# A change to a kernel

A Trainium2 kernel in Tile. Each change is traced through the code before it is run; then its result is given, and at the end why.

## The inputs

From the reference program:

~~~python
D_MODEL = 1024
BATCH = 1
SEQ = 256
DEPTH = 1
CONV_CH = 512
CONV_KERNEL = 31
ATTN_HEADS = 4
ATTN_HEAD_DIM = 64
ATTN_V_DIM = 2 * ATTN_HEAD_DIM
ATTN_WIDTH = ATTN_HEADS * ATTN_V_DIM
MIX_WIDTH = CONV_CH + ATTN_WIDTH
IN_COLS = 2 * CONV_CH + 3 * ATTN_WIDTH
N_EXPERTS = 32
TOP_K = 4
D_FF = D_MODEL
SWIGLU_LIMIT = 7.0
SWIGLU_ALPHA = 1.702
Q_BLOCK = 128
ROW_BLOCK = 256
N_MOD = 6
EPS = 1e-5
kernel_name = "hymba_conformer_diffattn_moe_adaln"
_drawn_inputs = setup_inputs
def setup_inputs(seed: int = 0) -> dict:
    key = jax.random.key(seed)
    ks = jax.random.split(key, 24)
    L, D, E = DEPTH, D_MODEL, N_EXPERTS
    n = lambda k, shape, s: jax.random.normal(k, shape, jnp.float32) * s
    return {
        "x": n(ks[0], (BATCH, SEQ, D), 1.0),
        "c": n(ks[1], (BATCH, D), 1.0),
        "w_ada": n(ks[2], (L, D, N_MOD * D), 0.5 * D ** -0.5),
        "b_ada": n(ks[3], (L, N_MOD * D), 0.02),
        "norm1_g": 1.0 + n(ks[4], (L, D), 0.02),
        "w_in": n(ks[5], (L, D, IN_COLS), D ** -0.5),
        "q_norm_g": 1.0 + n(ks[6], (L, ATTN_HEAD_DIM), 0.02),
        "k_norm_g": 1.0 + n(ks[7], (L, ATTN_HEAD_DIM), 0.02),
        "lambda_q1": n(ks[8], (L, ATTN_HEAD_DIM), 0.1),
        "lambda_k1": n(ks[9], (L, ATTN_HEAD_DIM), 0.1),
        "lambda_q2": n(ks[10], (L, ATTN_HEAD_DIM), 0.1),
        "lambda_k2": n(ks[11], (L, ATTN_HEAD_DIM), 0.1),
        "subln_g": 1.0 + n(ks[12], (L, ATTN_V_DIM), 0.02),
        "conv_w": n(ks[13], (L, CONV_KERNEL, CONV_CH), CONV_KERNEL ** -0.5),
        "conv_b": n(ks[14], (L, CONV_CH), 0.02),
        "conv_ln_g": 1.0 + n(ks[15], (L, CONV_CH), 0.02),
        "conv_ln_b": n(ks[16], (L, CONV_CH), 0.02),
        "w_out": n(ks[17], (L, MIX_WIDTH, D), MIX_WIDTH ** -0.5),
        "norm2_g": 1.0 + n(ks[18], (L, D), 0.02),
        "w_router": n(ks[19], (L, D, E), D ** -0.5),
        "b_router": n(ks[20], (L, E), 0.01),
        "w_gate_up": n(ks[21], (L, E, D, 2 * D_FF), D ** -0.5),
        "b_gate_up": n(ks[22], (L, E, 2 * D_FF), 0.02),
        "w_down": n(ks[23], (L, E, D_FF, D), D_FF ** -0.5),
        "b_down": n(jax.random.fold_in(key, 99), (L, E, D), 0.02),
    }
def setup_inputs(seed=0):
    import zlib
    import numpy as np
    out = dict(_drawn_inputs(seed))
    spreads = {}
    factors = {'norm1_g': 6.111,
     'q_norm_g': 8.0,
     'k_norm_g': 8.0,
     'lambda_q1': 3.524,
     'lambda_k1': 8.0,
     'lambda_q2': 8.0,
     'subln_g': 7.83,
     'conv_b': 8.0,
     'conv_ln_g': 8.0,
     'conv_ln_b': 8.0,
     'norm2_g': 3.878,
     'b_router': 4.593,
     'b_gate_up': 8.0,
     'b_down': 8.0}
    for name, (base, spread) in spreads.items():
        noise = np.random.default_rng([zlib.crc32(name.encode()), seed]).standard_normal(out[name].shape)
        drawn = base * np.exp(spread * noise) if base else spread * noise
        out[name] = __import__('jax').numpy.asarray(drawn.astype(out[name].dtype))
    for name, factor in factors.items():
        out[name] = (out[name] * factor).astype(out[name].dtype)
    return out
~~~

## The kernel

This version passes the check below. Parts that the changes do not touch are left out, as marked.

~~~python
import concourse.bass as bass
import concourse.tile as tile
from concourse import mybir
F32 = mybir.dt.float32
BF = mybir.dt.bfloat16
I32 = mybir.dt.int32
AF = mybir.ActivationFunctionType
OP = mybir.AluOpType
AX = mybir.AxisListType
ET = mybir.EngineType
PSUM = bass.MemoryType.PSUM
T = 256
NT = 2
KD = 8
NE = 32
EPS = 1e-5
LAM0 = 0.2
SLOPES = [2.0 ** (-2 * (h + 1)) for h in range(4)]
PC = {}
_n = 0
for _name, _w in (("c", 8), ("n1", 8), ("n2", 8), ("bada", 48), ("cw", 124), ("cb", 4), ("lg", 4), ("lb", 4),
                  ("qg", 1), ("kg", 1), ("sg", 1), ("lam", 256), ("br", 32), ("wr", 256)):
    PC[_name] = (_n, _n + _w)
    _n += _w
NPAR = _n
def hybrid_layer(tc, xT_d, par_d, ada_d, win_d, wout_d, bgu_d, bdn_d, wgu_d, wdn_d, out_d):
    nc = tc.nc
    V, A, G, TE = nc.vector, nc.scalar, nc.gpsimd, nc.tensor
    opened = []
    def pool(**kw):
        p = tc.tile_pool(reuse_waits="tile", **kw)
        r = p.__enter__()
        opened.append((r, p))
        return r
    def close(r):
# ... lines 36 to 42 stand in the diff
    nc.sync.dma_start(par, par_d)
    xT = cp.tile([128, KD, T], F32, name="xT")
    for i in range(2):
        nc.sync.dma_start(xT[:, 4 * i:4 * i + 4], xT_d[:, 4 * i:4 * i + 4])
    def pc(name, i=None, j=None):
        a, b = PC[name]
# ... lines 49 to 113 stand in the diff
        y = t.bitcast(F32)
        for i in range(3):
            V.tensor_tensor(u, y, y, OP.mult)
            between()
            V.scalar_tensor_tensor(u, u, -0.5, m, op0=OP.mult, op1=OP.mult)
            between()
            V.scalar_tensor_tensor(r if i == 2 else y, u, 1.5, y, op0=OP.add, op1=OP.mult)
            between()
        return r
    order = tc.manual_schedule(engines={ET.PE, ET.DVE, ET.Activation, ET.SP, ET.Pool})
    order.__enter__()
    zero = mid.tile([128, 512], BF, name="zero")
    V.memset(zero, 0.0)
    identf = cp.tile([128, 128], F32, name="identf")
    V.tensor_scalar(identf, dgrid, 0.0, None, op0=OP.is_equal)
# ... lines 129 to 134 stand in the diff
        TE.matmul(pcr[i % 2], zero[:, 0:128], zero, start=True, stop=True)
    cs = mid.tile([128, KD], F32, name="cs")
    A.activation(cs, pc("c"), AF.Sigmoid)
    V.tensor_mul(cs, cs, pc("c"))
    crow = cp.tile([128, 1024], F32, name="crow")
    for h in range(2):
# ... lines 141 to 146 stand in the diff
            w = ADA[s, q][:, i * 1024:i * 1024 + 1024]
            V.scalar_tensor_tensor(w, w, 1.0, crow, op0=OP.mult, op1=OP.mult,
                                   accum_out=modT[:, s, 2 * q + i:2 * q + i + 1])
        if 1 not in halves:
            return
        m = modT[:, s, 2 * q:2 * q + 2]
        V.tensor_add(m, m, pc("bada", 8 * s + 2 * q, 8 * s + 2 * q + 2))
# ... lines 154 to 173 stand in the diff
                A.activation(hT[:, k], hT[:, k], AF.Identity, scale=a1[:, k:k + 1], bias=modT[:, 0, k:k + 1])
# ... lines 175 to 284 stand in the diff
        if t == 0:
            SQ[w] = mid.tile([128, NT, 8], F32, name=f"sq{w}")
        sq = early.tile([128, 512], F32, name="sqq")
        A.activation(sq, PQ[w, t], AF.Square)
        V.tensor_reduce(SQ[w][:, t], sq.rearrange("p (g i) -> p g i", i=64), axis=AX.X, op=OP.add)
    def head_norm(w):
        r = rms_scale(SQ[w].rearrange("p a b -> p (a b)"), 64, 16, f"q{w}")
        for t in range(NT):
            qn = early.tile([128, 8, 64], F32, name="qn", bufs=2)
            V.tensor_mul(qn, PQ[w, t].rearrange("p (g i) -> p g i", i=64),
                         r[:, 8 * t:8 * t + 8, None].to_broadcast([128, 8, 64]))
            PQ[w, t] = qn
    def head_turn(w, t):
        qn = PQ[w, t]
        tp = ps_s.tile([128, 4, 128], F32, name="pt", bufs=2)
# ... lines 300 to 347 stand in the diff
    def head_out(i, **kw):
        sq = early.tile([128, 4, 128], F32, name="sqq")
        A.activation(sq, PO[i], AF.Square)
        ss = mid.tile([128, 4], F32, name="sso", bufs=2)
        V.tensor_reduce(ss, sq, axis=AX.X, op=OP.add)
        ro = rms_scale(ss, 128, 4, f"o{i}", **kw)
        V.tensor_mul(osb[:, 4 * i:4 * i + 4], PO[i], ro[:, :, None].to_broadcast([128, 4, 128]))
    def head_mix(h):
        pt = ps_s.tile([128, NT, 128], F32, name="pt", bufs=2)
        for t in range(NT):
# ... lines 358 to 447 stand in the diff
            o = (k % 2) * 1024 + d * 128
            TE.matmul(po4[d // 2][:, d % 2], WO[i][k // 2][:, o:o + 128], mixT[:, 4 * i + k],
                      start=first and k == 0 and d % 2 == 0, stop=last and k == 3, skip_group_check=True)
# ... lines 451 to 472 stand in the diff
    rv = rms_scale(vs, 1, NT, "c")
    for d in range(2, 5):
        out_proj(d, 1, (2, 3))
    rbc = ps_s.tile([128, T], F32, name="pt", bufs=2)
    for t in range(NT):
        TE.transpose(rbc[:, t * 128:t * 128 + 128], rv[:, t:t + 1].to_broadcast([128, 128]), identf)
# ... lines 479 to 503 stand in the diff
        counter[0] += 1
        return pl.tile([128, 2048], F32, name="w")
    def wchunk(src):
        t = wtile()
        nc.sync.dma_start(t, src)
# ... lines 509 to 516 stand in the diff
    G.memset(ones1, 1.0)
    def residual(d):
        V.scalar_tensor_tensor(x2[:, d], po4[d // 2][:, d % 2], modT[:, 2, d:d + 1], xT[:, d],
                               op0=OP.mult, op1=OP.add)
        S2[d] = late.tile([128, T], F32, name="s2", bufs=2)
        A.activation(S2[d] if d else s2all, x2[:, d], AF.Square)
        if 0 < d < 7:
            G.tensor_tensor(s2all, s2all, S2[d], OP.add)
    def route(d):
        for t in range(NT):
            ts = slice(t * 128, t * 128 + 128)
            TE.matmul(pl[:, t], x2[:, d, ts], wr[:, d], start=d == 0 and t == 0, stop=d == KD - 1,
                      skip_group_check=True)
    def squares(s2, first):
        for t in range(NT):
            TE.matmul(ss2[:, t:t + 1], s2[:, t * 128:t * 128 + 128], ones1, start=first and t == 0, stop=not first,
                      skip_group_check=True)
    def turn_x(t, q):
        px = ps_s.tile([128, 4, 128], F32, name="pt", bufs=2)
        for i in range(4):
# ... lines 537 to 550 stand in the diff
        if d in (6, 7):
            turn_x(d - 6, 0)
    squares(s2all, True)
    route(KD - 1)
    squares(S2[7], False)
    for t in range(NT):
        turn_x(t, 1)
    warm = ps_s.tile([128, 512], F32, name="pt", bufs=2)
    for i in range(8):
        TE.matmul(warm, zero[:, 0:128], zero, start=True, stop=True)
    r2 = rms_scale(ss2, 1024, NT, "2")
    L = cp.tile([128, NT, NE], F32, name="L")
    m8 = cp.tile([128, NT, 8], F32, name="m8")
    mk = cp.tile([128, NT, NE], F32, name="mk")
    eq = mid.tile([128, NT, NE], F32, name="eq")
    need = mid.tile([128, NT], F32, name="need")
    cum = mid.tile([128, NT, NE], F32, name="cum")
    ge = cp.tile([128, NT, NE], F32, name="ge")
    nmx = cp.tile([128, NT], F32, name="nmx")
    gs = cp.tile([128, NT], F32, name="gs")
    mkb = mid.tile([128, NT, NE], BF, name="mkb")
    for t in range(NT):
        V.scalar_tensor_tensor(L[:, t], pl[:, t], r2[:, t:t + 1], rbias, op0=OP.mult, op1=OP.add)
    for t in range(NT):
        V.max(m8[:, t], L[:, t])
    fourth = m8[:, :, 3:4].to_broadcast([128, NT, NE])
    V.tensor_tensor(eq, L, fourth, OP.is_equal)
    V.tensor_tensor(mk, L, fourth, OP.is_gt)
    V.tensor_reduce(need, mk, axis=AX.X, op=OP.add, negate=True)
    for t in range(NT):
        V.tensor_tensor_scan(cum[:, t], eq[:, t], eq[:, t], 0.0, op0=OP.add, op1=OP.max)
    V.tensor_scalar(need, need, 4.0, None, op0=OP.add)
    for t in range(NT):
        V.scalar_tensor_tensor(eq[:, t], cum[:, t], need[:, t:t + 1], eq[:, t], op0=OP.is_le, op1=OP.mult)
    V.tensor_add(mkb, mk, eq)
    pp = ps_s.tile([128, 3, NE], F32, name="pt", bufs=2)
    TE.matmul(pp[:, 0], before, mkb[:, 0], start=True, stop=True)
    TE.matmul(pp[:, 1], onesb, mkb[:, 0], start=True, stop=False)
    TE.matmul(pp[:, 1], before, mkb[:, 1], start=False, stop=True)
    TE.matmul(pp[:, 2], onesb, mkb[:, 0], start=True, stop=False)
    TE.matmul(pp[:, 2], onesb, mkb[:, 1], start=False, stop=True)
    warm = ps_s.tile([128, 512], F32, name="pt", bufs=2)
    for i in range(6):
        TE.matmul(warm, zero[:, 0:128], zero, start=True, stop=True)
    V.tensor_add(mk, mk, eq)
    pos = cp.tile([128, NT, NE], F32, name="pos")
# ... lines 597 to 603 stand in the diff
        if k % 2:
            A.activation(dst, src, AF.Identity, scale=a2[:, k:k + 1], bias=sh2[:, k:k + 1])
        else:
            V.tensor_scalar(dst, src, a2[:, k:k + 1], sh2[:, k:k + 1], op0=OP.mult, op1=OP.add)
    def hots(es, name, weight):
        hot = wk.tile([128, NT, 2, 64], F32, name=name)
        for t in range(NT):
            for i, e in enumerate(es):
                V.tensor_scalar(hot[:, t, i], iota[:, 0:64], pos[:, t, e:e + 1], weight(t, e),
                                op0=OP.is_equal, op1=OP.mult)
        return hot.rearrange("p a b c -> p a (b c)")
    def gate_hots(es):
        return hots(es, "hotg", lambda t, e: ge[:, t, e:e + 1])
    def prep_hot(p):
        PP[p] = hots((2 * p, 2 * p + 1), "hot", lambda t, e: r2[:, t:t + 1])
        XG[p] = wk.tile([128, KD, 128], F32, name="xg", bufs=2)
    def gather(p, q, tag="misc"):
        px = ps_e.tile([128, 4, 128], F32, name=tag)
        for i in range(4):
            k = 4 * q + i
            for t in range(NT):
                TE.matmul(px[:, i], xtok[:, t, k * 128:k * 128 + 128], PP[p][:, t], start=t == 0, stop=t == NT - 1)
        return px
    def gathered(p, q, px):
        for i in range(4):
            affine(XG[p][:, 4 * q + i], px[:, i], 4 * q + i)
    def prep_s(p, hot, tag="pg"):
        px = ps_e.tile([128, NT, 128], F32, name=tag)
        for t in range(NT):
            TE.transpose(px[:, t], hot[:, t], identf)
        S[p] = wk.tile([128, NT, 128], F32, name="s", bufs=2)
        A.activation(S[p], px, AF.Copy)
    def scatter(p):
        for d in range(KD):
            TE.matmul(Y[d // 2][:, d % 2], O[p][:, d * 128:d * 128 + 128], S[p].rearrange("p a b -> p (a b)"),
                      start=False, stop=False, skip_group_check=True)
    def scatter_one(d):
        TE.matmul(Y[d // 2][:, d % 2], O[NE // 2 - 1][0:64, d * 128:d * 128 + 128],
                  S[NE // 2 - 1].rearrange("p a b -> p (a b)")[0:64], start=False, stop=False, skip_group_check=True)
    def bias(e, g, tag=None):
        P = ps_e.tile([128, 512], F32, name=tag or ("pg", "pu")[g])
        for n in range(2):
            o = g * 1024 + n * 512
            TE.matmul(P[64 * n:64 * n + 64], ehot[:, e:e + 1].to_broadcast([96, 64]), b3[:, o:o + 512],
                      start=True, stop=False)
        return P
    def gate_up(P, xg, W, between=None):
        for k in range(KD):
            if between:
                between(k)
            for n in range(2):
                o = (k % 2) * 1024 + n * 512
                TE.matmul(P[64 * n:64 * n + 64], xg[:, k], W[k // 2][:, o:o + 512], start=False, stop=k == KD - 1)
        return P
    def act_g(P, sg=None):
        gp = wk.tile([128, 512], F32, name="gp")
        V.tensor_scalar(gp, P, 7.0, None, op0=OP.min)
        if sg is None:
            sg = wk.tile([128, 512], F32, name="sg")
        A.activation(sg, gp, AF.Sigmoid, scale=1.702)
        V.tensor_mul(sg, gp, sg)
        return sg
    def act_u(P, sg, out=None):
        y = wk.tile([128, 512], F32, name="gp")
        V.tensor_scalar(y, P, -7.0, 7.0, op0=OP.max, op1=OP.min)
        out = y if out is None else out
        V.scalar_tensor_tensor(out, y, 1.0, sg, op0=OP.add, op1=OP.mult)
        return out
    def turn(y, yT=None):
        px = ps_e.tile([128, 4, 128], F32, name="pu")
        for j in range(4):
            TE.transpose(px[:, j], y[:, j * 128:j * 128 + 128], identf)
        if yT is None:
            yT = wk.tile([128, 4, 128], F32, name="yT")
        A.activation(yT[:, 0:2], px[:, 0:2], AF.Copy)
        V.tensor_copy(yT[:, 2:4], px[:, 2:4])
        return yT
    def down_part(W, f, n):
        if W is LAST:
# ... lines 683 to 685 left out
    def down(yT, W):
        P = ps_e.tile([128, 512], F32, name="pd")
        for f in range(8):
            for n in range(2):
                half, j = divmod(f, 4)
# ... lines 691 to 693 left out
    def extra_hot(e, b):
        hot = wk.tile([128, NT, 64], F32, name="hx")
        for t in range(NT):
            V.tensor_scalar(hot[:, t], iota[:, 64 * b:64 * b + 64], pos[:, t, e:e + 1], r2[:, t:t + 1],
                            op0=OP.is_equal, op1=OP.mult)
        return hot
    def extra_gate(e, b, W, hot):
        xg = more2.rearrange("p (k s) -> p k s", k=KD)
        for q, tag in enumerate(("misc", "pd")):
# ... lines 703 to 710 left out
        for t in range(NT):
            V.tensor_scalar(hg[:, t], iota[:, None, 64 * b:64 * b + 64].to_broadcast([128, 2, 64]),
                            pos[:, t, e:e + 1], ge[:, t, e:e + 1], op0=OP.is_equal, op1=OP.mult)
        act_g(gate_up(bias(e, 0), xg, W), more3)
        px = ps_e.tile([128, NT, 128], F32, name="misc")
        for t in range(NT):
            TE.transpose(px[:, t], more1[:, t * 128:t * 128 + 128], identf)
        A.activation(more1.rearrange("p (a b) -> p a b", a=NT), px, AF.Copy)
    def extra_up(e, W):
        xg = more2.rearrange("p (k s) -> p k s", k=KD)
        act_u(gate_up(bias(e, 1, "pg"), xg, W), more3, more3)
    def extra_down(W):
        P = down(turn(more3, more2.rearrange("p (a b) -> p a b", a=4)), W)
        V.tensor_copy(more2[0:64], P[0:64])
        A.activation(more2[64:128], P[64:128], AF.Copy)
        for d in range(KD):
            hs = slice(d // 4 * 64, d // 4 * 64 + 64)
            TE.matmul(Y[d // 2][:, d % 2], more2[hs, (d % 4) * 128:(d % 4) * 128 + 128], more1[hs],
                      start=False, stop=False, skip_group_check=True)
# ... lines 730 to 737 left out
    def expert_weights(e, again=False):
# ... lines 739 to 741 left out
        for n in range(2):
            for g in range(2):
# ... lines 744 to 747 left out
                LAST.append(t)
        return gu, LAST
    close(late)
    close(ps_s)
    close(mid)
    wk = pool(name="work", bufs=1, side="left")
    ps_y = pool(name="ps_y", bufs=1, space=PSUM, side="left")
    ps_e = pool(name="ps_e", bufs=1, space=PSUM, side="right")
# ... lines 756 to 763 left out
    PG = bias(0, 0)
    V.tensor_reduce(counts[:, NE:NE + 1], counts[:, :NE], axis=AX.X, op=OP.max)
    V.tensor_scalar(counts[:, NE + 1:], counts[:, NE - 1:NE], 64.0, counts[:, NE:NE + 1], op0=OP.add, op1=OP.max)
    V.tensor_copy(cnt, counts)
    V.tensor_scalar(nmx, m8[:, :, 0], -1.0, None, op0=OP.mult)
    for t in range(NT):
        A.activation(ge[:, t], L[:, t], AF.Exp, bias=nmx[:, t:t + 1])
    V.tensor_mul(ge, ge, mk)
    V.tensor_reduce(gs, ge, axis=AX.X, op=OP.add)
    V.reciprocal(gs, gs)
    V.tensor_mul(ge, ge, gs[:, :, None].to_broadcast([128, NT, NE]))
# ... lines 775 to 777 left out
    def turn_gates(k):
        if k == 6:
            pgt = ps_e.tile([128, T], F32, name="pu")
            for t in range(NT):
                TE.transpose(pgt[0:32, t * 128:t * 128 + 128], ge[:, t], identf)
            V.tensor_copy(gT, pgt[0:32])
    for e in range(NE):
        p, i = divmod(e, 2)
        W, D = expert_weights(e)
        xg = XG[p][:, :, 64 * i:64 * i + 64]
        hx = extra_hot(e, 1)
        sg = act_g(gate_up(PG, xg, W[0:4], None if e else turn_gates))
# ... lines 790 to 814 left out
        if e == 0:
            for d in range(KD):
                TE.matmul(Y[d // 2][:, d % 2], bdn[:, d * 128:d * 128 + 128], gT, start=d % 2 == 0, stop=False,
                          skip_group_check=True)
        if last:
            break
        PG = bias(e + 1, 0)
# ... lines 822 to 859 left out
    with tc.If(late_n > 128):
        for j in range(4):
            TE.matmul(Y[j].rearrange("p a b -> p (a b)"), nil[:, 0:128], nil, start=True, stop=False,
                      skip_group_check=True)
# ... lines 864 to 866 left out
    with tc.If(most_n > 128):
        for e in range(NE):
            n = count(e, every)
            with tc.If(n > 128):
                W, D = expert_weights(e, True)
# ... lines 872 to 880 left out
def kernel(**inputs):
# ... lines 882 to 916 left out
    args = [nc.dram_tensor(k, v.shape, mybir.dt.from_np(v.dtype), kind="ExternalInput").ap()
            for k, v in arrays.items()]
    args.append(nc.dram_tensor("out_0_dram", (128, 8, 256), F32, kind="ExternalOutput").ap())
# ... lines 920 to 924 left out
~~~

## The check

Each version is built for the chip and then run in the instruction-level simulator with its race detector on. The run must end, and the outputs must be finite and agree with the reference within bounds. A version can fail by a data race, a semaphore race, a deadlock, NaN or inf, wrong values, a read of memory that it has not written, or a refusal by the build. The simulator fills memory that was never written with NaN and refuses most reads of bytes that still belong to an earlier tile. Tile gives a tile its slot at its first write; tiles of one tag take their slots in the order in which the code first writes them, while other ready work may be reordered; a deadlock over slots is found when the kernel is built.

## Change 1, to the kernel above

~~~diff
--- before.py
+++ after.py
@@ -36,7 +36,8 @@
         i = [j for j, (a, _) in enumerate(opened) if a is r][0]
         opened.pop(i)[1].__exit__(None, None, None)
     cp = pool(name="keep", bufs=1, side="left")
-    ringA = pool(name="ringA", bufs=12, side="left")
+    ringA = pool(name="ringA", bufs=8, side="left")
+    ringW = pool(name="ringW", bufs=4, side="left")
     mid = pool(name="mid", bufs=1, side="left")
     early = pool(name="early", bufs=1, side="right")
     par = mid.tile([128, NPAR], F32, name="par")
@@ -49,65 +50,52 @@
         if i is None:
             return par[:, a:b]
         return par[:, a + i:a + (i + 1 if j is None else j)]
-    def chunk(src):
-        t = ringA.tile([128, 2048], F32, name="w")
+    def chunk(src, pl=ringA):
+        t = pl.tile([128, 2048], F32, name="w")
         nc.sync.dma_start(t, src)
         return t
     ADA, WI, WO = {}, {}, {}
-    def mod_product(i):
-        w = ADA[5, i // 2][:, i % 2 * 1024:i % 2 * 1024 + 1024]
-        G.tensor_mul(w, w, crow)
-    def mod_sum(i):
-        w = ADA[5, i // 2][:, i % 2 * 1024:i % 2 * 1024 + 1024]
-        A.activation(w, w, AF.Copy, accum_out=modT[:, 5, i:i + 1])
     def load_ada(s, q):
         ADA[s, q] = chunk(ada_d[s, q])
     pad = early.tile([128, 4, T + 30], F32, name="pad")
     acc = early.tile([128, 4, T], F32, name="acc")
     mean512 = early.tile([128, 128], F32, name="mean512")
     lp = early.tile([128, 2, 64], F32, name="lp")
-    hT = early.tile([128, KD, T], F32, name="hT")
-    pre1 = early.tile([128, T], F32, name="prod", bufs=5)
-    rest = early.tile([128, T], F32, name="rest")
+    sq1 = early.tile([128, KD, T], F32, name="hT")
+    qT = early.tile([128, 4, T], F32, name="qT")
+    kT = early.tile([128, 4, T], F32, name="kT")
+    alibi = early.tile([128, 4, NT, T], BF, name="alibi")
+    bgu = early.tile([NE, 2048], F32, name="s8")
+    vt = early.tile([128, NT, 512], F32, name="vt")
     b3m = early.tile([NE, 2048], BF, name="osb")
     dist = early.tile([128, NT, T], F32, name="sqq")
-    vt = early.tile([128, NT, 512], F32, name="vt")
-    kT = early.tile([128, 4, T], F32, name="kT")
-    bgu = early.tile([NE, 2048], F32, name="s8")
-    sq1 = early.tile([128, KD, T], F32, name="qz")
-    alibi = early.tile([128, 4, NT, T], BF, name="alibi")
     for q in range(4):
         load_ada(1, q)
         load_ada(0, q)
         WI[0, q] = chunk(win_d[q])
         if q == 0:
             nc.sync.dma_start(bgu, bgu_d)
-    for w in range(3):
+    for w in range(2):
         for c in range(2):
             WI[1 + w, c] = chunk(win_d[4 + 2 * w + c])
-        if w < 2:
-            load_ada(4, 2 * w)
-            load_ada(4, 2 * w + 1)
-        if w == 1:
-            load_ada(3, 0)
-            load_ada(3, 1)
-    for s, q in [(3, 2), (3, 3)] + [(2, q) for q in range(4)]:
-        load_ada(s, q)
-    for i in (1, 0):
-        WO[i] = [chunk(wout_d[i, c]) for c in range(2)]
     for q in range(4):
-        load_ada(5, q)
+        load_ada(4, q)
+    for c in range(2):
+        WI[3, c] = chunk(win_d[8 + c])
+    diags = [ringW.tile([128, 2048], F32, name="w") for i in range(2)]
+    for s in (3, 2):
+        for q in range(4):
+            load_ada(s, q)
+    WO[1] = [chunk(wout_d[1, c], ringW) for c in range(2)]
     dgrid = mid.tile([128, 128], I32, name="dgrid")
     G.iota(dgrid, pattern=[[1, 128]], base=0, channel_multiplier=-1)
     iota = cp.tile([128, T], F32, name="iota")
     G.iota(iota, pattern=[[1, T]], base=1, channel_multiplier=0, allow_small_or_imprecise_dtypes=True)
     G.iota(dist, pattern=[[-128, NT], [1, T]], base=0, channel_multiplier=-1,
            allow_small_or_imprecise_dtypes=True)
-    def rms_scale(ss, n, width, tag, pl=None, between=lambda: None, pre=None, **kw):
-        names = ["prod"] * 4 if pl else [x + tag for x in ("rm", "rr", "rsi", "rsu")]
-        m, r, t, u = [pre if i == 0 and pre is not None else (pl or (cp if tag == "2" and i == 1 else mid)).tile([128, width], I32 if i == 2 else F32,
-                                                                         name=x, **kw)
-                      for i, x in enumerate(names)]
+    def rms_scale(ss, n, width, tag, between=lambda: None):
+        m, r, t, u = [(cp if tag == "2" and i == 1 else mid).tile([128, width], I32 if i == 2 else F32, name=x + tag)
+                      for i, x in enumerate(("rm", "rr", "rsi", "rsu"))]
         V.tensor_scalar(m, ss, 1.0 / n, EPS, op0=OP.mult, op1=OP.add)
         between()
         V.tensor_scalar(t, m.bitcast(I32), -0.5, 1597463007.0, op0=OP.mult, op1=OP.add)
@@ -129,6 +117,10 @@
     V.memset(mean512, 1.0 / 512)
     V.memset(pad[:, :, 0:15], 0.0)
     V.memset(pad[:, :, 15 + T:], 0.0)
+    quad = mid.tile([128, 1], F32, name="quad")
+    V.memset(quad, 0.0)
+    for i in range(4):
+        V.memset(quad[32 * i:32 * i + 1], 1.0)
     ps_c = pool(name="ps_c", bufs=1, space=PSUM, side="right")
     pcr = [ps_c.tile([128, 512], F32, name=f"cr{i}") for i in range(2)]
     for i in range(8):
@@ -141,6 +133,8 @@
         for k in range(4):
             TE.transpose(pcr[h][:, k * 128:k * 128 + 128], cs[:, 4 * h + k:4 * h + k + 1].to_broadcast([128, 128]),
                          identf)
+    for h in range(2):
+        A.activation(crow[:, 512 * h:512 * h + 512], pcr[h], AF.Copy)
     modT = cp.tile([128, 6, KD], F32, name="modT")
     def mod(s, q, halves=(0, 1)):
         for i in halves:
@@ -154,20 +148,30 @@
     for q in range(4):
         part = slice(2 * q, 2 * q + 2)
         A.activation(sq1[:, part], xT[:, part], AF.Square)
-    for h in range(2):
-        A.activation(crow[:, 512 * h:512 * h + 512], pcr[h], AF.Copy)
-    ss1 = ps_c.tile([128, T], F32, name="rb")
+    ssr = ps_c.tile([128, T], F32, name="ss")
     for k in range(KD):
-        TE.matmul(ss1, mean512, sq1[:, k], start=k == 0, stop=k == KD - 1)
-    r1 = rms_scale(ss1, 2, T, "1", early, pre=pre1, bufs=5)
-    pcv = [ps_c.tile([128, 2, T], F32, name=f"cv{j}") for j in range(4)]
+        g = k % 4 * 32
+        TE.matmul(ssr[g:g + 32], mean512[:, 0:32], sq1[:, k], start=k < 4, stop=k > 3)
+    ssrow = mid.tile([128, T], F32, name="ssrow")
+    A.activation(ssrow, ssr, AF.Copy)
+    ss1 = ps_c.tile([128, NT], F32, name="ss")
+    for t in range(NT):
+        TE.matmul(ss1[:, t:t + 1], ssrow[:, t * 128:t * 128 + 128], quad, start=True, stop=True)
     a1 = mid.tile([128, KD], F32, name="a1")
     def scale1(q):
         ks = slice(2 * q, 2 * q + 2)
         V.scalar_tensor_tensor(a1[:, ks], modT[:, 1, ks], 1.0, pc("n1", 2 * q, 2 * q + 2), op0=OP.add, op1=OP.mult)
+    mod(1, 0)
+    scale1(0)
+    r1 = rms_scale(ss1, 2, NT, "1")
+    mod(0, 0)
+    rb = ps_c.tile([128, T], F32, name="rb")
+    for t in range(NT):
+        TE.transpose(rb[:, t * 128:t * 128 + 128], r1[:, t:t + 1].to_broadcast([128, 128]), identf)
+    hT = early.tile([128, KD, T], F32, name="hT")
     def norm_x(q):
         ks = slice(2 * q, 2 * q + 2)
-        G.tensor_mul(hT[:, ks], xT[:, ks], r1[:, None, :].to_broadcast([128, 2, T]))
+        V.tensor_mul(hT[:, ks], xT[:, ks], rb[:, None, :].to_broadcast([128, 2, T]))
     def make_h(q):
         for k in range(2 * q, 2 * q + 2):
             if k % 2:
@@ -175,110 +179,111 @@
             else:
                 V.tensor_scalar(hT[:, k], hT[:, k], a1[:, k:k + 1], modT[:, 0, k:k + 1],
                                 op0=OP.mult, op1=OP.add)
-    def conv_in(q, j, g):
-        for kk in range(2):
-            k = 2 * q + kk
-            o = kk * 1024 + g * 512 + j * 128
-            TE.matmul(pcv[j][:, g], WI[0, q][:, o:o + 128], hT[:, k], start=k == 0 and g == 0,
-                      stop=k == KD - 1, skip_group_check=True)
-    qz = early.tile([128, 2, 4, T], F32, name="qz")
-    norm_x(0)
-    norm_x(1)
-    G.memset(qz, 0.0)
-    norm_x(2)
-    norm_x(3)
-    CUT = 28
-    slow = [(2, i) for i in range(5)]
-    for i in range(31):
-        slow += [(3, i)] + [(2, i + 5)] * (i < 26)
-    slow += [(1, i) for i in range(CUT)]
-    fast = [(j, i) for i in range(31) for j in (1, 0) if j == 0 or i >= CUT]
-    def tap(j, i):
-        return pad[:, j, i:i + T], pc("cw", 31 * j + i)
-    def slow_taps(n):
-        for _ in range(min(n, len(slow))):
-            j, i = slow.pop(0)
-            x, w = tap(j, i)
+    pcv = [ps_c.tile([128, 2, T], F32, name=f"cv{j}") for j in range(4)]
+    def conv_in(q, j):
+        for g in range(2):
+            for kk in range(2):
+                k = 2 * q + kk
+                o = kk * 1024 + g * 512 + j * 128
+                TE.matmul(pcv[j][:, g], WI[0, q][:, o:o + 128], hT[:, k], start=k == 0 and g == 0,
+                          stop=k == KD - 1, skip_group_check=True)
+    JS = (2, 3, 1, 0)
+    todo = [(j, i) for j in JS[:3] for i in range(31)]
+    dtodo, ptodo = list(range(31)), list(range(31))
+    def taps(n):
+        for _ in range(min(n, len(todo))):
+            j, i = todo.pop(0)
+            x, w = pad[:, j, i:i + T], pc("cw", 31 * j + i)
             if i == 0:
-                A.activation(acc[:, j], x, AF.Identity, scale=w, bias=pc("cb", j))
+                V.tensor_scalar(acc[:, j], x, w, pc("cb", j), op0=OP.mult, op1=OP.add)
             else:
-                prod = early.tile([128, T], F32, name="prod", bufs=5)
-                A.activation(prod, x, AF.Copy, scale=w)
-                G.tensor_tensor(acc[:, j], acc[:, j], prod, OP.add)
-    def fast_taps(n):
-        for _ in range(min(n, len(fast))):
-            j, i = fast.pop(0)
-            x, w = tap(j, i)
-            if j == 0 and i == 0:
-                V.tensor_scalar(acc[:, 0], x, w, pc("cb", 0), op0=OP.mult, op1=OP.add)
-            elif i == CUT and j == 1:
-                V.tensor_scalar(rest, x, w, None, op0=OP.mult)
-            else:
-                a = acc[:, 0] if j == 0 else rest
-                V.scalar_tensor_tensor(a, x, w, a, op0=OP.mult, op1=OP.add)
+                V.scalar_tensor_tensor(acc[:, j], x, w, acc[:, j], op0=OP.mult, op1=OP.add)
+    def diag(i):
+        return diags[i // 16][:, i % 16 * 128:i % 16 * 128 + 128]
+    def make_diags(n):
+        for _ in range(min(n, len(dtodo))):
+            i = dtodo.pop(0)
+            A.activation(diag(i), identf, AF.Copy, scale=pc("cw", i))
+    CV = []
+    def pe_taps(n):
+        if not CV:
+            CV.append(ps_s.tile([128, T], F32, name="pc"))
+        for _ in range(min(n, len(ptodo))):
+            i = ptodo.pop(0)
+            TE.matmul(CV[0], diag(i), pad[:, 0, i:i + T], start=i == 0, stop=i == 30)
     tiny = mid.tile([128, 1], F32, name="tiny")
     def table(f):
         A.activation(tiny, identf[:, 0:1], f)
-    for q in range(4):
+    b3 = cp.tile([96, 2048], BF, name="b3")
+    identb = mid.tile([128, 128], BF, name="identb")
+    before = mid.tile([128, 128], BF, name="before")
+    onesb = mid.tile([128, 128], BF, name="onesb")
+    ehot = cp.tile([96, NE], BF, name="ehot")
+    eh = early.tile([96, 3, NE], F32, name="eh")
+    lam = mid.tile([128, 2], F32, name="lam")
+    gq8 = mid.tile([128, 1], F32, name="gq8")
+    sg8 = mid.tile([128, 1], F32, name="sg8")
+    norm_x(0)
+    make_h(0)
+    A.activation(b3[0:32], bgu, AF.Copy)
+    A.activation(dist, dist, AF.Abs)
+    V.tensor_sub(bgu, bgu, b3[0:32])
+    norm_x(1)
+    V.tensor_scalar(identb, dgrid, 0.0, None, op0=OP.is_equal)
+    V.tensor_scalar(before, dgrid, 0.0, None, op0=OP.is_gt)
+    V.memset(onesb, 1.0)
+    for j in JS:
+        conv_in(0, j)
+    mod(1, 1)
+    scale1(1)
+    mod(0, 1)
+    make_h(1)
+    A.activation(b3m, bgu, AF.Copy)
+    for h in range(2):
+        A.activation(alibi[:, h], dist, AF.Copy, scale=-SLOPES[h])
+    norm_x(2)
+    norm_x(3)
+    V.tensor_sub(bgu, bgu, b3m)
+    for j in JS:
+        conv_in(1, j)
+    for q in (2, 3):
         mod(1, q)
         scale1(q)
         mod(0, q)
         make_h(q)
-        if q == 3:
+        if q == 2:
+            A.activation(b3[32:64], b3m, AF.Copy)
+            A.activation(b3[64:96], bgu, AF.Copy)
+            for h in range(2, 4):
+                A.activation(alibi[:, h], dist, AF.Copy, scale=-SLOPES[h])
+            for i in range(3):
+                V.tensor_scalar(eh[:, i], dgrid[:96, :NE], -32.0 * i, None, op0=OP.is_equal)
+            V.tensor_add(eh[:, 0], eh[:, 0], eh[:, 1])
+            V.tensor_add(ehot, eh[:, 0], eh[:, 2])
+            for i in range(2):
+                V.tensor_mul(lp[:, i], pc("lam", 128 * i, 128 * i + 64), pc("lam", 128 * i + 64, 128 * i + 128))
+            V.tensor_reduce(lam, lp, axis=AX.X, op=OP.add)
+            make_diags(12)
+            V.tensor_scalar(gq8, pc("qg"), 0.125, None, op0=OP.mult)
+            V.tensor_scalar(sg8, pc("sg"), 1.0 - LAM0, None, op0=OP.mult)
+        else:
             table(AF.Sigmoid)
-        for j in (2, 3, 1, 0):
-            for g in range(2):
-                conv_in(q, j, g)
+        for j in JS:
+            conv_in(q, j)
             if q == 3:
                 sg = early.tile([128, T], F32, name="sg", bufs=3)
                 A.activation(sg, pcv[j][:, 1], AF.Sigmoid)
                 V.tensor_mul(pad[:, j, 15:15 + T], pcv[j][:, 0], sg)
-                slow_taps((5, 6, 0, 0)[(2, 3, 1, 0).index(j)])
-        if q == 0:
-            b3 = cp.tile([96, 2048], BF, name="b3")
-            A.activation(b3[0:32], bgu, AF.Copy)
-            G.tensor_tensor(bgu, bgu, b3[0:32], OP.subtract)
-            identb = mid.tile([128, 128], BF, name="identb")
-            V.tensor_scalar(identb, dgrid, 0.0, None, op0=OP.is_equal)
-            before = mid.tile([128, 128], BF, name="before")
-            V.tensor_scalar(before, dgrid, 0.0, None, op0=OP.is_gt)
-            onesb = mid.tile([128, 128], BF, name="onesb")
-            V.memset(onesb, 1.0)
-            A.activation(dist, dist, AF.Abs)
-            for h in range(2):
-                A.activation(alibi[:, h], dist, AF.Copy, scale=-SLOPES[h])
-        if q == 1:
-            A.activation(b3m, bgu, AF.Copy)
-            G.tensor_tensor(bgu, bgu, b3m, OP.subtract)
-            A.activation(b3[32:64], b3m, AF.Copy)
-            for h in range(2, 4):
-                A.activation(alibi[:, h], dist, AF.Copy, scale=-SLOPES[h])
-            ehot = cp.tile([96, NE], BF, name="ehot")
-            eh = early.tile([96, 3, NE], F32, name="eh")
-            for i in range(3):
-                V.tensor_scalar(eh[:, i], dgrid[:96, :NE], -32.0 * i, None, op0=OP.is_equal)
-            V.tensor_add(eh[:, 0], eh[:, 0], eh[:, 1])
-            V.tensor_add(ehot, eh[:, 0], eh[:, 2])
-            lam = mid.tile([128, 2], F32, name="lam")
-            for i in range(2):
-                V.tensor_mul(lp[:, i], pc("lam", 128 * i, 128 * i + 64), pc("lam", 128 * i + 64, 128 * i + 128))
-            V.tensor_reduce(lam, lp, axis=AX.X, op=OP.add)
-            gq8 = mid.tile([128, 1], F32, name="gq8")
-            V.tensor_scalar(gq8, pc("qg"), 0.125, None, op0=OP.mult)
-            sg8 = mid.tile([128, 1], F32, name="sg8")
-            V.tensor_scalar(sg8, pc("sg"), 1.0 - LAM0, None, op0=OP.mult)
-        if q == 2:
-            A.activation(b3[64:96], bgu, AF.Copy)
+                taps(4)
     close(ps_c)
     ps_s = pool(name="ps_s", bufs=1, space=PSUM, side="right")
     mixT = mid.tile([128, KD, T], F32, name="mixT")
     pall = early.tile([128, 8, T], F32, name="s8")
     osb = early.tile([128, 8, 128], F32, name="osb")
     PQ, SQ = {}, {}
-    def proj(w, t, ks=range(KD)):
-        if ks[0] == 0:
-            PQ[w, t] = ps_s.tile([128, 512], F32, name="pq", bufs=4)
-        for k in ks:
+    def proj(w, t):
+        PQ[w, t] = ps_s.tile([128, 512], F32, name="pq", bufs=4)
+        for k in range(KD):
             TE.matmul(PQ[w, t], hT[:, k, t * 128:t * 128 + 128],
                       WI[1 + w, k // 4][:, (k % 4) * 512:(k % 4) * 512 + 512], start=k == 0, stop=k == KD - 1)
     def head_squares(w, t):
@@ -300,48 +305,48 @@
         for h in range(4):
             TE.transpose(tp[:, h], qn[:, 2 * h:2 * h + 2].rearrange("p a b -> p (a b)"), identf)
         ts = slice(t * 128, t * 128 + 128)
-        if w == 0:
-            A.activation(qz[0:64, 0, :, ts], tp[0:64], AF.Copy, scale=gq8[0:64])
-            A.activation(qz[64:128, 1, :, ts], tp[64:128], AF.Copy, scale=gq8[64:128])
-        else:
-            A.activation(kT[:, :, ts], tp, AF.Copy, scale=pc("kg"))
+        A.activation((qT, kT)[w][:, :, ts], tp, AF.Copy, scale=(gq8, pc("kg"))[w])
     SC, SM = {}, {}
-    def scores(u):
-        h, t = divmod(u, 2)
-        SC[u] = sp = ps_s.tile([128, 2, T], F32, name="pq", bufs=4)
+    def scores(h):
+        SC[h] = sp = [ps_s.tile([128, NT, T], F32, name="pq", bufs=4) for c in range(2)]
+        for t in range(NT):
+            for c in range(2):
+                cs_ = slice(64 * c, 64 * c + 64)
+                TE.matmul(sp[c][:, t], qT[cs_, h, t * 128:t * 128 + 128], kT[cs_, h], start=t == 0, stop=False,
+                          skip_group_check=True)
         for c in range(2):
-            TE.matmul(sp[:, c], qz[:, c, h, t * 128:t * 128 + 128], kT[:, h], start=c == 0, stop=False,
-                      skip_group_check=True)
-        TE.matmul(sp, identb, alibi[:, h, t, None, :].to_broadcast([128, 2, T]), start=False, stop=True,
-                  skip_group_check=True)
-    def softmax(u):
-        sp = SC.pop(u)
-        nm = early.tile([128, 2], F32, name="nm", bufs=2)
-        V.tensor_reduce(nm, sp, axis=AX.X, op=OP.max, negate=True)
-        p1 = early.tile([128, T], F32, name="sg", bufs=3)
-        sm = early.tile([128, 2], F32, name="smx", bufs=3)
+            TE.matmul(sp[c], identb, alibi[:, h], start=False, stop=True, skip_group_check=True)
+    def softmax(h):
+        sp = SC.pop(h)
+        nm = early.tile([128, 2, NT], F32, name="nm", bufs=2)
         for c in range(2):
-            A.activation(pall[:, u] if c == 0 else p1, sp[:, c], AF.Exp, bias=nm[:, c:c + 1],
-                         accum_out=sm[:, c:c + 1])
-        SM[u] = p1, sm
-    def sums(u):
-        p1, sm = SM[u]
+            V.tensor_reduce(nm[:, c], sp[c], axis=AX.X, op=OP.max, negate=True)
+        p1 = early.tile([128, NT, T], F32, name="p1", bufs=2)
+        sm = early.tile([128, 2, NT], F32, name="smx", bufs=2)
+        for c in range(2):
+            for t in range(NT):
+                A.activation(p1[:, t] if c else pall[:, 2 * h + t], sp[c][:, t], AF.Exp, bias=nm[:, c, t:t + 1],
+                             accum_out=sm[:, c, t:t + 1])
+        SM[h] = p1, sm
+    def difference(h):
+        p1, sm = SM.pop(h)
         V.reciprocal(sm, sm)
-        V.tensor_mul(sm[:, 1:2], sm[:, 1:2], nlam)
-    def difference(u):
-        p1, sm = SM.pop(u)
-        V.tensor_scalar(pall[:, u], pall[:, u], sm[:, 0:1], None, op0=OP.mult)
-        V.scalar_tensor_tensor(pall[:, u], p1, sm[:, 1:2], pall[:, u], op0=OP.mult, op1=OP.add)
+        V.tensor_mul(sm[:, 1], sm[:, 1], nlam.to_broadcast([128, NT]))
+        for t in range(NT):
+            p0 = pall[:, 2 * h + t]
+            V.tensor_scalar(p0, p0, sm[:, 0, t:t + 1], None, op0=OP.mult)
+            V.scalar_tensor_tensor(p0, p1[:, t], sm[:, 1, t:t + 1], p0, op0=OP.mult, op1=OP.add)
     PO = {}
-    def turn_p(u):
-        pt = ps_s.tile([128, NT, 128], F32, name="pt", bufs=2)
-        for kt in range(NT):
-            TE.transpose(pt[:, kt], pall[:, u, kt * 128:kt * 128 + 128], identf)
-        A.activation(pall[:, u], pt.rearrange("p a b -> p (a b)"), AF.Copy)
+    def turn_p(h):
+        for u in (2 * h, 2 * h + 1):
+            pt = ps_s.tile([128, NT, 128], F32, name="pt", bufs=2)
+            for kt in range(NT):
+                TE.transpose(pt[:, kt], pall[:, u, kt * 128:kt * 128 + 128], identf)
+            A.activation(pall[:, u], pt.rearrange("p a b -> p (a b)"), AF.Copy)
     def attend(u):
         h = u // 2
         if u % 4 == 0:
-            PO[u // 4] = ps_s.tile([128, 4, 128], F32, name="po", bufs=2)
+            PO[u // 4] = ps_s.tile([128, 4, 128], F32, name="po")
         po = PO[u // 4][:, u % 4]
         for kt in range(NT):
             TE.matmul(po, pall[:, u, kt * 128:kt * 128 + 128], vt[:, kt, h * 128:h * 128 + 128], start=kt == 0, stop=kt == NT - 1)
@@ -358,90 +363,75 @@
             TE.transpose(pt[:, t], osb[:, 2 * h + t], identf)
         A.activation(mixT[:, 4 + h], pt.rearrange("p a b -> p (a b)"), AF.Copy, scale=sg8)
     proj(0, 0)
-    slow_taps(9)
-    fast_taps(16)
+    taps(12)
+    make_diags(8)
     head_squares(0, 0)
     proj(0, 1)
-    slow_taps(10)
+    taps(14)
+    make_diags(11)
+    head_squares(0, 1)
+    proj(1, 0)
+    head_norm(0)
     mod(4, 0)
-    mod(4, 1)
-    head_squares(0, 1)
-    head_norm(0)
-    proj(1, 0)
-    slow_taps(10)
-    mod(4, 2)
     head_squares(1, 0)
+    proj(1, 1)
+    for q in range(1, 4):
+        mod(4, q)
+    taps(4)
     head_turn(0, 0)
     head_turn(0, 1)
-    proj(1, 1)
-    slow_taps(9)
-    mod(4, 3)
-    mod(3, 0)
-    mod(3, 1, [0])
     head_squares(1, 1)
-    head_norm(1)
-    proj(2, 0)
     A.activation(lam, lam, AF.Exp)
     nlam = mid.tile([128, 1], F32, name="nlam")
     V.tensor_sub(nlam, lam[:, 1:2], lam[:, 0:1])
     V.tensor_scalar(nlam, nlam, -LAM0, None, op0=OP.add)
-    slow_taps(10)
-    mod(3, 1, [1])
-    mod(3, 2)
+    proj(2, 0)
+    head_norm(1)
+    mod(3, 0)
+    mod(3, 1)
     head_turn(1, 0)
     head_turn(1, 1)
     A.activation(vt[:, 0], PQ[2, 0], AF.Copy)
-    for u in range(8):
-        scores(u)
-        if u == 7:
-            proj(2, 1, [7])
-            A.activation(vt[:, 1], PQ[2, 1], AF.Copy)
-        softmax(u)
-        if u > 0:
-            sums(u - 1)
-        if u > 1:
-            difference(u - 2)
-        if u < 7:
-            proj(2, 1, [u])
-        if u > 2:
-            turn_p(u - 3)
-        slow_taps(3 if u < 3 else 2)
-        if u in (1, 3):
-            mod(3, 3, [u // 2])
-        elif u:
-            fast_taps(1)
-    sh2 = modT[:, 3]
-    rbias = mid.tile([128, NE], F32, name="rbias")
-    sb = ps_s.tile([128, NE], F32, name="po", bufs=2)
-    for k in range(KD):
-        TE.matmul(sb, sh2[:, k:k + 1].to_broadcast([128, 128]), pc("wr", 32 * k, 32 * k + 32),
-                  start=k == 0, stop=k == KD - 1)
+    scores(0)
+    proj(2, 1)
+    taps(8)
+    softmax(0)
+    A.activation(vt[:, 1], PQ[2, 1], AF.Copy)
+    scores(1)
+    taps(8)
+    difference(0)
+    pe_taps(8)
+    softmax(1)
+    turn_p(0)
+    taps(6)
+    difference(1)
+    scores(2)
+    pe_taps(8)
+    turn_p(1)
+    softmax(2)
     for u in range(4):
         attend(u)
-    sums(7)
-    difference(6)
-    turn_p(5)
-    difference(7)
-    V.tensor_add(rbias, sb, pc("br"))
-    turn_p(6)
+    taps(6)
+    difference(2)
+    scores(3)
+    pe_taps(8)
+    turn_p(2)
+    softmax(3)
     head_out(0)
-    slow_taps(2)
-    turn_p(7)
-    mod(2, 0, [0])
-    slow_taps(4)
+    difference(3)
+    pe_taps(7)
+    A.activation(acc[:, 0], CV[0], AF.Identity, bias=pc("cb", 0))
+    WO[0] = [chunk(wout_d[0, c], ringW) for c in range(2)]
+    for q in range(4):
+        load_ada(5, q)
+    turn_p(3)
+    taps(93)
     for u in range(4, 8):
         attend(u)
-    head_out(1, between=lambda: fast_taps(1))
-    fast_taps(62)
-    warm = ps_s.tile([128, 512], F32, name="pq", bufs=4)
-    for i in range(10):
-        TE.matmul(warm, zero[:, 0:128], zero, start=True, stop=True)
     for h in range(2):
         head_mix(h)
-    slow_taps(93)
+    head_out(1)
     table(AF.Sigmoid)
-    for i in range(6):
-        mod_product(i)
     po4 = [ps_s.tile([128, 2, T], F32, name="pq", bufs=4) for i in range(4)]
     def out_proj(d, i, ks, first=False, last=False):
         for k in ks:
@@ -451,22 +441,22 @@
     a2 = cp.tile([128, KD], F32, name="a2")
     for d in range(KD):
         out_proj(d, 1, (0, 1), True)
-    V.tensor_add(acc[:, 1], acc[:, 1], rest)
-    mod(2, 0, [1])
-    mu = ps_s.tile([128, T], F32, name="po", bufs=2)
-    for j in (2, 3, 0, 1):
-        TE.matmul(mu, mean512, acc[:, j], start=j == 2, stop=j == 1)
+    mu = ps_s.tile([128, T], F32, name="pc")
+    for j in JS:
+        TE.matmul(mu, mean512, acc[:, j], start=j == JS[0], stop=j == JS[-1])
     for h in (2, 3):
         head_mix(h)
+    mod(3, 2)
     V.tensor_sub(acc, acc, mu[:, None, :].to_broadcast([128, 4, T]))
     sqc = early.tile([128, 4, T + 30], F32, name="pad")
     A.activation(sqc[:, :, :T], acc, AF.Square)
-    for i in range(4):
-        mod_sum(i)
-    mod(2, 1)
+    V.scalar_tensor_tensor(a2, modT[:, 4], 1.0, pc("n2"), op0=OP.add, op1=OP.mult)
+    wr = mid.tile([128, KD, NE], F32, name="wr")
+    V.tensor_mul(wr, pc("wr").rearrange("p (k e) -> p k e", e=NE), a2[:, :, None].to_broadcast([128, KD, NE]))
+    mod(2, 0)
     for d in range(2):
         out_proj(d, 1, (2, 3))
-    vs = ps_s.tile([128, 2], F32, name="po", bufs=2)
+    vs = ps_s.tile([128, 2], F32, name="po")
     for t in range(NT):
         for j in range(4):
             TE.matmul(vs[:, t:t + 1], sqc[:, j, t * 128:t * 128 + 128], mean512[:, 0:1], start=j == 0, stop=j == 3)
@@ -479,25 +469,24 @@
     for j in range(4):
         V.tensor_mul(acc[:, j], acc[:, j], rbc)
         A.activation(sqc[:, j, :T], acc[:, j], AF.Sigmoid, scale=pc("lg", j), bias=pc("lb", j))
-        if j % 2:
-            G.tensor_scalar(acc[:, j], acc[:, j], pc("lg", j), pc("lb", j), op0=OP.mult, op1=OP.add)
+        V.tensor_scalar(acc[:, j], acc[:, j], pc("lg", j), pc("lb", j), op0=OP.mult, op1=OP.add)
     for j in range(4):
-        if j % 2 == 0:
-            V.tensor_scalar(acc[:, j], acc[:, j], pc("lg", j), pc("lb", j), op0=OP.mult, op1=OP.add)
         V.tensor_mul(mixT[:, j], acc[:, j], sqc[:, j, :T])
-    mod_product(6)
-    mod_product(7)
-    mod_sum(4)
-    mod_sum(5)
     for d in range(5, KD):
         out_proj(d, 1, (2, 3))
-    V.scalar_tensor_tensor(a2, modT[:, 4], 1.0, pc("n2"), op0=OP.add, op1=OP.mult)
-    wr = mid.tile([128, KD, NE], F32, name="wr")
-    V.tensor_mul(wr, pc("wr").rearrange("p (k e) -> p k e", e=NE), a2[:, :, None].to_broadcast([128, KD, NE]))
+    mod(2, 1)
+    mod(3, 3)
+    sh2 = modT[:, 3]
+    rbias = mid.tile([128, NE], F32, name="rbias")
+    sb = ps_s.tile([128, NE], F32, name="pc")
+    for k in range(KD):
+        TE.matmul(sb, sh2[:, k:k + 1].to_broadcast([128, 128]), pc("wr", 32 * k, 32 * k + 32),
+                  start=k == 0, stop=k == KD - 1)
+    V.tensor_add(rbias, sb, pc("br"))
     close(early)
     ringB = pool(name="ringB", bufs=7, side="right")
     late = pool(name="late", bufs=1, side="right")
-    pattern = [ringB] * 7 + [ringA] * 12
+    pattern = [ringA] * 8 + [ringB] * 7 + [ringW] * 4
     counter = [0]
     def wtile():
         pl = pattern[(counter[0]) % len(pattern)]
@@ -509,8 +498,8 @@
         return t
     x2 = xT
     xtok = cp.tile([128, NT, 1024], F32, name="xtok")
-    ss2 = ps_s.tile([128, 2], F32, name="po", bufs=2)
-    pl = ps_s.tile([128, NT, NE], F32, name="po", bufs=2)
+    ss2 = ps_s.tile([128, 2], F32, name="po")
+    pl = ps_s.tile([128, NT, NE], F32, name="pc")
     S2 = {}
     s2all = late.tile([128, T], F32, name="s2all")
     ones1 = late.tile([128, 1], F32, name="ones1")
@@ -537,14 +526,12 @@
             TE.transpose(px[:, i], x2[:, 4 * q + i, t * 128:t * 128 + 128], identf)
         A.activation(xtok[:, t, q * 512:q * 512 + 512], px.rearrange("p a b -> p (a b)"), AF.Copy)
     before_d = None
-    MODS = {0: (2, 2), 2: (2, 3, [0]), 1: (2, 3, [1])}
-    for d in (0, 2, 1, 3, 4, 6, 5, 7):
+    MODS = {0: (2, 2), 1: (2, 3), 3: (5, 0), 4: (5, 1), 6: (5, 2), 5: (5, 3)}
+    for d in (0, 1, 2, 3, 4, 6, 5, 7):
         out_proj(d, 0, range(4), last=True)
         residual(d)
         if d in MODS:
             mod(*MODS[d])
-        if d in (3, 4):
-            mod_sum(d + 3)
         if before_d is not None:
             route(before_d)
         before_d = d
@@ -597,7 +584,6 @@
     V.scalar_tensor_tensor(pos, pp[:, 0:2], 1.0, mk, op0=OP.add, op1=OP.mult)
     counts = cp.tile([1, NE + 2], F32, name="counts")
     V.tensor_copy(counts[:, :NE], pp[0:1, 2])
-    V.tensor_add(modT[:, 5], modT[:, 5], pc("bada", 40, 48))
     cnt = cp.tile([1, NE + 2], I32, name="cnt")
     XG, S, O, PP = {}, {}, {}, {}
     def affine(dst, src, k):
~~~

### Trace

1. The diff, hunk by hunk.
- `ringA` goes from 12 to 8 buffers; new pool `ringW` has 4.
- Loads: `chunk` takes a pool; `mod_product`/`mod_sum` go; `early` tiles change (`sq1` under tag `hT`; new `qT`; `prod`, `rest`, `qz` go); load order changes; two `diags` tiles in `ringW`; `rms_scale` loses `pl`/`pre`.
- `quad` is built; the `crow` copy moves up.
- Norm 1: `ssr` in four quadrants, `ssrow`, `ss1`, `rb`.
- Conv: `taps` on VectorE, `make_diags`/`pe_taps` for channel block 0.
- Attention: `scores`, `softmax` and the rest go per head; PSUM tags become `pq` 4, `pt` 2, `po` 1, `pc` 1.
- Modulation calls are redistributed; the weight pattern becomes `[ringA] * 8 + [ringB] * 7 + [ringW] * 4`; the late `bada` add is removed.

2. Space. Both rings total 12 × 8 KiB before and after. `early` loses `prod` 5120, `rest` 1024 and `qz` 8192 bytes, and gains `qT` 4096 and `p1` 2 × 2048. `mid` gains `ssrow` 1024 plus tiny tiles. In the later phase, `ringB` 57344 plus `late` of about 3 KiB is some 6 KB below the old `early` of about 66 KB, so `mid`'s extra 1 KiB sits inside what already fitted.

3. PSUM banks. `ps_c` holds `cr0`, `cr1`, `ss`, `rb`, `cv0..3`: 8. `ps_s` holds 4 + 2 + 1 + 1 = 8. Both exactly fill the space.

4. `ssr`. For k=0..3, g=0,32,64,96 with `start=k < 4`; k=4..7 return to the same quadrants with stop. Does one start clear another open group's bits? The Trainium skill's PSUM page gives the zero region as bank × written quadrants, and each group owns one quadrant of 32 columns, so no. All 32 rows of a quadrant hold the same partial sum. `quad` is 1.0 at rows 0, 32, 64, 96 and zero elsewhere, after the full memset. Thus `ss1` is the total over 512, and `rms_scale(ss1, 2, NT, "1")` divides by 1024 in all. `ssr` and `ss1` share tag `ss`; the `ssrow` copy precedes the write of `ss1`. The second `start=True` in `ss1` clears bits, not the finished column t=0.

5. `hT` shares its slot with `sq1`. The last reads of `sq1` are the `ssr` matmuls, before `norm_x(0)`. `norm_x` now reads `rb` in PSUM and `xT` in SBUF on VectorE: one PSUM input, legal. `rb` is filled by transposes of `r1` broadcast, giving `rb[:, token]`, the orientation `xT` needs. Each `make_h(q)` follows `norm_x(q)`, `scale1(q)` and `mod(0, q)`.

6. Other shared tags. `bgu` and `pall` share `s8`: the last `bgu` read is `A.activation(b3[64:96], bgu, AF.Copy)` at q=2, before `pall`. `b3m` is written after q=0 and read in `tensor_sub` and at q=2, before `osb`. `dist` ends with the h=2,3 `alibi` copies before `sq` takes `sqq`. `pad` ends with the taps before `sqc`.

7. Can `ringA` stall with 8 slots? Number its loads: 0–11 the triples, 12–15 `WI[1]`, `WI[2]`, 16–19 ADA 4, 20–21 `WI[3]`, 22–25 ADA 3, 26–29 ADA 2, 30–33 ADA 5. Load 8 needs load 0, freed by `mod(1, 0)`. Load 20 needs 12, freed after `proj(0, 1)`. Load 24 needs 16, freed by `mod(4, 0)`, before its own use. Load 28 can take the slot of 22, freed by `mod(3, 0)`, or of 20, freed after `proj(2, 1)`. Load 33 can take the slot of 26 (ADA 2,0), freed by `mod(2, 0)` before the residual loop uses `mod(5, 3)`. No load waits on an instruction that needs it.

8. `ringW`. First writes are the `WO[1]` DMAs, then `make_diags`; these fill four slots. `WO[0]` must wait. It is issued after `pe_taps(7)`, so the diagonals' readers already precede it. If it took the slots of `WO[1]` instead, those free after `out_proj(d, 1, ...)`, all before `out_proj(d, 0, ...)`. Later SP work (ADA 5, experts) is consumed only after that point. No cycle in either reading.

9. Diagonals and taps. `make_diags` calls: 12 + 8 + 11 = 31, all before the first `pe_taps(8)`. `pe_taps`: 8 + 8 + 8 + 7 = 31; i=0 starts, i=30 stops, and i=30 lies at `diags[1]` columns 1792–1919. Then `CV[0]` is read into `acc[:, 0]` with bias. `taps`: 16 during the conv, then 12 + 14 + 4 + 8 + 8 + 6 + 6 = 58, so 74 of 93; `taps(93)` finishes the 19 left. The first trip touches only j=2, whose `pad` was just written. `mu` comes after all four blocks.

10. `pq` rotation: PQ00, 01, 10, 11, 20, s0a, s0b, PQ21, s1a, s1b, s2a, s2b, s3a, s3b, then four `po4`. PQ20 takes PQ00's slot after `head_norm(0)`. s0a/s0b take PQ01/PQ10, after `head_norm(1)`. PQ21 takes PQ11, also read there. s1a takes PQ20 after `vt[:, 0]` is copied, s1b takes s0a after `softmax(0)`. s2b takes PQ21 after `vt[:, 1]`. s3 follows `softmax(1)`. Each release is earlier in program order.

11. `po` and `pc` with one buffer. `PO[1]` is first written in `attend(4)`, after `head_out(0)`. `vs` comes after `head_out(1)`, and `ss2` after `vs` is consumed. `pc`: `CV[0]`, `mu`, `sb`, `pl`; each is read (`acc[:, 0]`, `tensor_sub`, `rbias`) before the next is written.

12. `scores`. Partitions 0–63 and 64–127 of `qT` replace the zero-padded `qz`. c=0 writes `sp[0]` and c=1 writes `sp[1]`, each a full bank, so within one head the two row tiles never share one. The full-height alibi matmul then accumulates into each; the skill's TensorE page says matmuls start and end in program order. t=1 with start False overwrites since bits were cleared at t=0. Both 64-row contractions are right.

13. Softmax order: `difference(h)` precedes `turn_p(h)` for every h; `attend(0..3)` follows `turn_p(0)`, `turn_p(1)`; `attend(4..7)` follows `turn_p(3)`. `p1` has two buffers and head h+2 writes after `difference(h)`. `head_mix(0)` and `(1)` read only `osb` 0–3, written by `head_out(0)`; 2 and 3 follow `head_out(1)`.

14. Modulation coverage. Parts 0, 1, 4, 3 get q=0..3. Part 4 is complete before `a2`; part 3 before `sb`. Part 2: q=0,1 early, then `MODS` 0 and 1 give q=2,3 before residuals 4 to 7. Part 5: four `MODS` entries, each adding its `bada` slice inside `mod`, so the removed whole-row add is accounted for.

15. Expert weights. `wtile` starts on `ringA`, whose tenants end with `mod(5, 3)`, earlier in program order. The bodies of `expert_weights` are left out.

16. Forecast: no fault found. The riskiest access is the `ringW` reuse by `WO[0]`; it closes because `pe_taps(7)` precedes the chunk calls. Next is the `ssr` quadrant accumulation, closed by the bank × quadrant zero region. The run is expected to pass.

Verdict before the run: it passes the check (chance of passing: 84 in 100).

### Result

The version passed the check. It also gave the right result on a Trainium2 chip.

## Why change 1 passed

A near version deadlocked:

~~~text
DeadlockException: Deadlock detected!
Tile w_126 (needed by I-127, InstDMACopy from kernel.py::55) is waiting for a slot of tag 'w' (without tag= or offset=, a tile's tag is its name) of pool 'ringA' (bufs=8); all of that tag's slots are held by w_110, w_112, w_114, w_116, w_118, w_120, w_122, w_124.
Tile w_132 (needed by I-351, InstActivation from kernel.py::209) is waiting for a slot of tag 'w' (without tag= or offset=, a tile's tag is its name) of pool 'ringW' (bufs=4); all of that tag's slots are held by w_150, w_152, w_154, w_156.
If the tiles on a line above must be live at the same time, raise bufs= for their tag or give some of them another tag.
[cut]
~~~

From that version to this one:

~~~diff
--- before.py
+++ after.py
@@ -87,8 +87,5 @@
         for q in range(4):
             load_ada(s, q)
-    for i in (1, 0):
-        WO[i] = [chunk(wout_d[i, c], ringW) for c in range(2)]
-    for q in range(4):
-        load_ada(5, q)
+    WO[1] = [chunk(wout_d[1, c], ringW) for c in range(2)]
     dgrid = mid.tile([128, 128], I32, name="dgrid")
     G.iota(dgrid, pattern=[[1, 128]], base=0, channel_multiplier=-1)
@@ -425,4 +422,7 @@
     pe_taps(7)
     A.activation(acc[:, 0], CV[0], AF.Identity, bias=pc("cb", 0))
+    WO[0] = [chunk(wout_d[0, c], ringW) for c in range(2)]
+    for q in range(4):
+        load_ada(5, q)
     turn_p(3)
     taps(93)
~~~

The riskiest place is pool `ringW` with four buffers, shared by the two `diags` and the `WO` chunks. Tile gives a slot at the first write, and the first write of a diagonal is `A.activation(diag(i), identf, AF.Copy, scale=pc("cw", i))`, far below its `tile` call.

In the near version, `for i in (1, 0):` loaded both `WO` pairs into `ringW` before that. The message shows all four slots held by w_150 to w_156 and w_132 waiting for the activation at line 209. With the near version's three extra lines, line 209 is the `A.activation` in `make_diags`, and its first write is to `diags[0]`, so w_132 is `diags[0]` and the four holders are the `WO` loads. `WO` slots free only after `out_proj`, which stands far behind the blocked Activation work. The `ringA` wait of w_126 is likely a consequence: its holders need later Activation work too.

In this version only `WO[1]` is loaded early: two chunks plus two diagonals fill four slots. `WO[0] = [chunk(wout_d[0, c], ringW) for c in range(2)]` stands after `pe_taps(7)`, the last reader of the diagonals, and `load_ada(5, q)` moves behind it. That a slot is given at the first write comes from the stated check; that it stays held while readers are still to come fits the message. The near version has no program, so nothing reached a chip; this one ran right there.

The trace in hindsight. The forecast was right. Step 8 decided it: it counted `WO[1]` and the diagonals as four slots and put the `WO[0]` load after `pe_taps(7)`, an order the near version lacked. Step 7 closed the eight-slot `ringA` order. Recounted: 12 + 8 + 11 = 31 diagonals, 8 + 8 + 8 + 7 = 31 PE taps, 16 + 58 = 74 taps with 19 left, and 8 banks in each of `ps_c` and `ps_s`. Step 15 rested partly on left-out lines. The result settles the doubts about space, slot order and the quadrant accumulation of `ssr`; the last also on the chip.

To carry over. When tiles filled by compute share a small ring with DMA loads, count slots in order of first writes, not `tile` calls. Check that loads issued ahead leave a slot for every tile whose consumer must run before those loads are released.
